# A change to a kernel

A Trainium2 kernel in Tile. Each change is traced through the code before it is run; then its result is given, and at the end why.

## The inputs

From the reference program:

~~~python
D_MODEL = 1024
BATCH = 1
SEQ = 2048
DEPTH = 1
N_META = 16
D_SSD = D_MODEL
SSD_HEAD_DIM = 64
SSD_HEADS = D_SSD // SSD_HEAD_DIM
SSD_GROUPS = 4
SSD_STATE = 128
SSD_CONV_K = 4
SSD_CHUNK = 128
SSD_CONV_DIM = D_SSD + 2 * SSD_GROUPS * SSD_STATE
GLA_HEADS = 4
GLA_DK = D_MODEL // 2
GLA_DV = D_MODEL
GLA_HEAD_K = GLA_DK // GLA_HEADS
GLA_HEAD_V = GLA_DV // GLA_HEADS
GLA_GATE_RANK = 16
GLA_GATE_TEMP = 16.0
GLA_CHUNK = 64
N_BRANCH = 2
D_BRANCH = D_MODEL
IN_WIDTHS = (
    D_SSD,
    SSD_CONV_DIM,
    SSD_HEADS,
    GLA_DK,
    GLA_DK,
    GLA_DV,
    GLA_DV,
    GLA_GATE_RANK,
    N_BRANCH * D_MODEL,
)
N_IN = sum(IN_WIDTHS)
EPS = 1e-6
kernel_name = "hybrid_ssd_gla_gated_merge"
_drawn_inputs = setup_inputs
def setup_inputs(seed: int = 0) -> dict:
    key = jax.random.key(seed)
    ks = jax.random.split(key, 16)
    f32 = jnp.float32
    nrm = jax.random.normal
    x = nrm(ks[0], (BATCH, SEQ, D_MODEL), f32)
    meta_tokens = nrm(ks[1], (N_META, D_MODEL), f32)
    norm_w = 1.0 + 0.02 * nrm(ks[2], (DEPTH, D_MODEL), f32)
    w_in = nrm(ks[3], (DEPTH, D_MODEL, N_IN), f32) * D_MODEL ** -0.5
    conv_w = nrm(ks[4], (DEPTH, SSD_CONV_K, SSD_CONV_DIM), f32) * SSD_CONV_K ** -0.5
    conv_b = 0.02 * nrm(ks[5], (DEPTH, SSD_CONV_DIM), f32)
    dt_init = jnp.exp(jax.random.uniform(ks[6], (DEPTH, SSD_HEADS), f32,
                                         minval=math.log(1e-3), maxval=math.log(1e-1)))
    dt_bias = dt_init + jnp.log(-jnp.expm1(-dt_init))
    a_log = jnp.log(jax.random.uniform(ks[7], (DEPTH, SSD_HEADS), f32, minval=1.0, maxval=16.0))
    d_skip = 1.0 + 0.1 * nrm(ks[8], (DEPTH, SSD_HEADS), f32)
    ssd_norm_w = 1.0 + 0.02 * nrm(ks[9], (DEPTH, D_SSD), f32)
    gla_gate_w2 = nrm(ks[10], (DEPTH, GLA_GATE_RANK, GLA_DK), f32) * GLA_GATE_RANK ** -0.5
    gla_gate_b = 0.5 * nrm(ks[11], (DEPTH, GLA_DK), f32)
    gla_norm_w = 1.0 + 0.02 * nrm(ks[12], (DEPTH, GLA_HEAD_V), f32)
    w_branch = nrm(ks[13], (DEPTH, N_BRANCH, D_BRANCH, D_MODEL), f32) * D_BRANCH ** -0.5
    w_out = nrm(ks[14], (DEPTH, D_MODEL, D_MODEL), f32) * D_MODEL ** -0.5
    final_norm_w = 1.0 + 0.02 * nrm(ks[15], (D_MODEL,), f32)
    return {"x": x, "meta_tokens": meta_tokens, "norm_w": norm_w, "w_in": w_in,
            "conv_w": conv_w, "conv_b": conv_b, "dt_bias": dt_bias, "a_log": a_log,
            "d_skip": d_skip, "ssd_norm_w": ssd_norm_w, "gla_gate_w2": gla_gate_w2,
            "gla_gate_b": gla_gate_b, "gla_norm_w": gla_norm_w, "w_branch": w_branch,
            "w_out": w_out, "final_norm_w": final_norm_w}
def setup_inputs(seed=0):
    import zlib
    import numpy as np
    out = dict(_drawn_inputs(seed))
    spreads = {}
    factors = {'norm_w': 3.013,
     'conv_b': 19.448,
     'ssd_norm_w': 200.0,
     'gla_norm_w': 106.192,
     'final_norm_w': 23.433,
     'd_skip': 62.073}
    for name, (base, spread) in spreads.items():
        noise = np.random.default_rng([zlib.crc32(name.encode()), seed]).standard_normal(out[name].shape)
        drawn = base * np.exp(spread * noise) if base else spread * noise
        out[name] = __import__('jax').numpy.asarray(drawn.astype(out[name].dtype))
    for name, factor in factors.items():
        out[name] = (out[name] * factor).astype(out[name].dtype)
    return out
~~~

## The kernel

This version passes the check below. Parts that the changes do not touch are left out, as marked.

~~~python
from contextlib import ExitStack
import concourse.bass as bass
import concourse.tile as tile
from concourse import mybir
from concourse._compat import with_exitstack
F32 = mybir.dt.float32
F32R = mybir.dt.float32r
BF16 = mybir.dt.bfloat16
U8 = mybir.dt.uint8
AF = mybir.ActivationFunctionType
ALU = mybir.AluOpType
P = 128
D = 1024
KT = 8
META = 16
BLK = 512
NCH = BLK // P
SG = 4
GH = 4
NH = 16
EPS = 1e-6
NWR = 3
NSQ = 5
NT4 = 5
NACT = 8
NC1 = 6
LEVELS = (64, 32, 16, 8, 4, 2)
NMSK = len(LEVELS) + 1
QSCALE = 128.0 ** -0.5
ITEMP = 1.0 / 16.0
T_SSD = 0
T_GLA = 16
T_GATE = 32
@with_exitstack
def trunk_kernel(ctx: ExitStack, tc: tile.TileContext, xm, xmt, w_feat, w_tok, w_zm, w_br, w_o,
                 cf32, cmsk, pvec, fnw, hvec, gw2, out):
    nc = tc.nc
    seq = xm.shape[0] - META
    nblk = seq // BLK
    cnt = [0]
    def mk(pool, shape, dt, tag, **kw):
        cnt[0] += 1
        return pool.tile(shape, dt, tag=tag, name=f"{tag}_{cnt[0]}", **kw)
    base = ctx.enter_context(tc.tile_pool(name="base", bufs=1))
    wdram = ctx.enter_context(tc.tile_pool(name="wdram", bufs=1, space=bass.MemoryType.DRAM))
    dpool = ctx.enter_context(tc.tile_pool(name="dpool", bufs=2, space=bass.MemoryType.DRAM))
    mhalf = base.tile([P, 4], F32, name="mhalf")
    nc.vector.memset(mhalf, -0.5)
    def left(name):
        return wdram.tile([P, BLK], F32, tag=name, name=name, bufs=1)
    u_left = [[left(f"u_{b}_{kt}") for kt in range(KT)] for b in range(nblk)]
    y_left = [[[left(f"y{n}_{b}_{kt}") for kt in range(KT)] for b in range(nblk)] for n in range(2)]
    HB = BLK // 2
    UNIT = 2 * BLK
    nsb = seq // UNIT
    def make_sums(pool, tag, nb, braw, sums, j, c, store):
        cs = slice(c * HB, (c + 1) * HB)
        pair = [mk(pool, [P, 512], F32, tag, bufs=nb).rearrange("p (i c) -> p i c", i=2) for _ in range(2)]
        for r, (k, t) in zip((t[:, i] for t in pair for i in range(2)), ((0, 1), (0, 0), (1, 1), (1, 0))):
            nc.sync.dma_start(r, braw(4 * k + j, t)[:, cs])
        yield
        (b12, b11), (b22, b21) = [(t[:, 0], t[:, 1]) for t in pair]
        for o, x, y in ((b11, b12, b11), (b12, b22, b12), (b22, b22, b11), (b21, b21, b22)):
            nc.gpsimd.tensor_tensor(o, x, y, op=ALU.subtract)
        yield
        for dst, src in zip(sums, pair):
            store.dma_start(dst[j][:, :, cs], src)
    def new_sums(name):
        return [[wdram.tile([P, 2, BLK], F32, tag=f"{name}_t{i}_{j}", name=f"{name}_t{i}_{j}", bufs=1)
                 for j in range(4)] for i in range(2)]
    def braw_u(s):
        return lambda k, t: u_left[2 * s + t][k]
    def braw_y(n, s):
        return lambda k, t: y_left[n][2 * s + t][k]
    def braw_o(k, t):
        return w_o[t, :, k * BLK:(k + 1) * BLK]
# ... lines 77 to 90 left out
    upool = inputs.enter_context(tc.tile_pool(name="upool", bufs=2))
    wpool = inputs.enter_context(tc.tile_pool(name="wpool", bufs=3))
    first = ctx.enter_context(ExitStack())
    def pool1(name, bufs):
        return first.enter_context(tc.tile_pool(name=name, bufs=bufs, side="right"))
    bpool, wk, sm, const = pool1("bpool", 1), pool1("wk", 2), pool1("sm", 4), pool1("const", 1)
    pj = ctx.enter_context(tc.tile_pool(name="pj", bufs=3, space=bass.MemoryType.PSUM))
    pt = ctx.enter_context(tc.tile_pool(name="pt", bufs=3, space=bass.MemoryType.PSUM))
    pc = ctx.enter_context(tc.tile_pool(name="pc", bufs=2, space=bass.MemoryType.PSUM))
    def bank(pool, tag):
        return mk(pool, [P, 512], F32, tag)
    cst = const.tile([P, 4, P], F32, name="cst")
# ... lines 103 to 105 left out
    pv = const.tile([P, 118], F32, name="pv")
# ... lines 107 to 113 left out
    ones_r = const.tile([P, P], F32R, name="ones_r")
# ... lines 115 to 118 left out
    s_ssd = const.tile([P, SG, 256], F32, name="s_ssd")
    s_gla = const.tile([P, GH, 256], F32, name="s_gla")
    tails = const.tile([P, 16, 3], F32, name="tails")
    nc.vector.memset(tails, 0.0)
    kept, unsaved = {}, []
    def load_w(key, src):
        n = src.shape[-1]
        hl = mk(wpool, [P, 2, 512], F32R, "whl", bufs=4)[:, :, :n]
        if key in kept:
            nc.sync.dma_start(hl.bitcast(F32), kept[key])
        else:
            save(2)
            raw = raws.pop(key) if key in raws else load_raw(src)
            nc.scalar.activation(hl[:, 0], raw, AF.Copy)
            nc.gpsimd.tensor_tensor(hl[:, 1], raw, hl[:, 0].bitcast(F32), op=ALU.subtract)
            kept[key] = wdram.tile([P, 2, n], F32, tag="k_" + key, name="k_" + key, bufs=1)
            unsaved.append((kept[key], hl.bitcast(F32)))
        return hl[:, 0], hl[:, 1]
    raws = {}
    def load_raw(src):
        raw = mk(wpool, [P, 512], F32, "wr", bufs=NWR)[:, :src.shape[-1]]
        nc.sync.dma_start(raw, src)
        return raw
    def save(n):
        while len(unsaved) > n:
            nc.sync.dma_start(*unsaved.pop(0))
    def accum(ps, stat, mov, first, last, **kw):
        (sh, sl), (mh, ml) = stat, mov
        nc.tensor.matmul(ps, sh, mh, start=first, stop=False, **kw)
        nc.tensor.matmul(ps, sh, ml, start=False, stop=False, **kw)
        nc.tensor.matmul(ps, sl, mh, start=False, stop=last, **kw)
    def proj_feat(key, src, segs, moving):
        pss = [bank(pj, "pj") for _ in segs]
        for half in range(2):
            h, lo = load_w(f"{key}_{half}", src[:, half * 512:(half + 1) * 512])
            for k4 in range(4):
                kt = half * 4 + k4
                cs = slice(k4 * P, (k4 + 1) * P)
                for ps, (a, n) in zip(pss, segs):
                    accum(ps[:, :n], (h[:, cs], lo[:, cs]), moving(kt, a, n), kt == 0, kt == KT - 1)
        return pss
    def proj_tok(key, src, u, starts, banks, width=256, per=2, sub=None):
        nq = KT // per
        opened = set()
        for q0 in range(0, nq, 2):
            if q0 == nq // 2:
                yield
            ws = [load_w(f"{key}_{q}", src[:, q * per * width:(q + 1) * per * width]) for q in (q0, q0 + 1)]
            for i, ((bk, ps), a) in enumerate(zip(banks, starts)):
                c0 = sub if sub is not None and i >= NCH else 0
                for k2 in range(2 * per):
                    kt = q0 * per + k2
                    h, lo = ws[k2 // per]
                    cs = slice(k2 % per * width + c0, (k2 % per + 1) * width)
                    accum(ps[:, c0:width], tuple(t[:, kt, a:a + P] for t in u),
                          (h[:, cs], lo[:, cs]), bk not in opened, kt == KT - 1, skip_group_check=True)
                    opened.add(bk)
    def halves_of(pool, tag):
        bks = [bank(pool, tag) for _ in range(2)]
        return bks, [(i // 2, bks[i // 2][:, i % 2 * 256:(i % 2 + 1) * 256]) for i in range(4)]
    def rstd_of(ssq, n, scale):
        r = mk(sm, [P, 4], F32, "rstd")
        nc.vector.tensor_scalar(r[:, :n], ssq, scale, EPS, op0=ALU.mult, op1=ALU.add)
        nc.gpsimd.tensor_tensor(r[:, :n], r[:, :n], mhalf[:, :n], op=ALU.pow)
        return r
    def split(h, lo, src):
        nc.scalar.activation(h, src, AF.Copy)
        nc.vector.tensor_tensor(lo, src, h.bitcast(F32), op=ALU.subtract)
    def load_u(b):
        m0 = META if b == 0 else 0
        row0 = META - m0 + b * BLK
        tt = m0 + BLK
        pair = mk(upool, [P, 2, KT * (META + BLK)], F32R, "u")[:, :, :KT * tt]
        uh, ul = [pair[:, i].rearrange("p (k t) -> p k t", k=KT) for i in range(2)]
        def rows_rstd(r0, n, vector=False):
            ss = mk(sm, [P, 1], F32, "ss")
            if m0:
                xt = mk(wk, [P, D], F32, "tok4", bufs=NT4)
                nc.sync.dma_start(xt[:n], xm[r0:r0 + n, :])
                if vector:
                    nc.vector.scalar_tensor_tensor(xt[:n], xt[:n], 1.0, xt[:n], op0=ALU.mult, op1=ALU.mult,
                                                   accum_out=ss[:n])
                else:
                    nc.scalar.activation(xt[:n], xt[:n], AF.Square, accum_out=ss[:n])
            else:
                s2 = mk(sm, [P, 2], F32, "ss2")
                for i in range(2):
                    xt = mk(wk, [P, META + BLK], F32, "acc")[:, :BLK]
                    nc.sync.dma_start(xt, xm[r0:r0 + n, i * BLK:(i + 1) * BLK])
                    nc.scalar.activation(xt, xt, AF.Square, accum_out=s2[:, i:i + 1])
                nc.vector.tensor_tensor(ss, s2[:, 0:1], s2[:, 1:2], op=ALU.add)
# ... lines 210 to 214 left out
        if m0:
            rm_s = rows_rstd(0, META, True)
        for c in range(NCH):
            rs.append(rows_rstd(META + b * BLK + c * P, P, c % 2))
# ... lines 219 to 251 left out
    def fetch_u(b):
        next_u[b] = yield from load_u(b)
    for _ in fetch_u(0):
        pass
    nc.sync.dma_start(cst[:, 2:], cf32[:, 2:])
    hv = const.tile([P, 2, NH], F32, name="hv")
    nc.sync.dma_start(hv, hvec)
    hcw = const.tile([P, 16, 4], F32, name="hcw")
    nc.vector.tensor_scalar(hcw, conv_w, 0.5, None, op0=ALU.mult)
    hcb = const.tile([P, 16], F32, name="hcb")
    nc.vector.tensor_scalar(hcb, conv_b, 0.5, None, op0=ALU.mult)
    hsw = const.tile([P, 8], F32, name="hsw")
    nc.vector.tensor_scalar(hsw, ssd_w, 0.5, None, op0=ALU.mult)
    hgw = const.tile([P, 2], F32, name="hgw")
    nc.vector.tensor_scalar(hgw, gla_w, 0.5, None, op0=ALU.mult)
    nega = const.tile([P, NH], F32, name="nega")
    nc.scalar.activation(nega, hv[:, 1], AF.Exp)
    nc.vector.tensor_scalar(nega, nega, -1.0, None, op0=ALU.mult)
    w2 = const.tile([48, 512], F32R, name="w2")
    msk = const.tile([P, NMSK, P], U8, name="msk")
    def late_constants():
        w2r = mk(wk, [P, META + BLK], F32, "act", bufs=NACT)[:48, :512]
        for i in range(3):
            nc.sync.dma_start(w2r[16 * i:16 * i + 16, :], gw2)
        nc.scalar.activation(w2, w2r, AF.Copy)
        nc.vector.tensor_tensor(w2[32:48], w2r[32:48], w2[32:48].bitcast(F32), op=ALU.subtract)
        mstg = mk(wk, [P, D], F32, "tok4", bufs=NT4)[:, :NMSK * P]
        nc.sync.dma_start(mstg, cmsk)
        nc.vector.tensor_copy(msk.rearrange("p l t -> p (l t)"), mstg)
    class Block:
        pass
    def new_block(b, u):
        o = Block()
        o.b, o.u = b, u
        o.m0 = META if b == 0 else 0
        o.tt = o.m0 + BLK
        o.segs_all = [(0, o.tt // 2), (o.tt // 2, o.tt // 2)] if b == 0 else [(0, BLK)]
        o.segs_real = [(o.m0, BLK)]
        o.starts = [o.m0 + c * P for c in range(NCH)]
        o.chunks = ([(0, META)] if o.m0 else []) + [(a, P) for a in o.starts]
        o.ci0 = 1 if o.m0 else 0
        o.nck = len(o.chunks)
        for nm in ("tkd", "tkc", "wde", "ecu", "dec"):
            setattr(o, nm, mk(bpool, [P, 5, NH], F32, nm, bufs=2))
        o.cumd = mk(dpool, [NH, BLK], F32, "cumd")
        o.g_all = mk(bpool, [P, GH, META + BLK], F32, "g_all")
        o.alr = mk(bpool, [P, 5, 48], F32, "alr")
        o.mov = lambda kt, a, n: tuple(t[:, kt, a:a + n] for t in u)
        return o
    def dt_chain(o, psd):
        m0, nck, ci0 = o.m0, o.nck, o.ci0
        tkd, tkc, wde, ecu, dec = o.tkd, o.tkc, o.wde, o.ecu, o.dec
        def t80(tag):
            return mk(sm, [P, 5, NH], F32, tag, bufs=1)[:, :nck]
        x = t80("dx")
        for i in range(nck):
            nc.vector.tensor_tensor(x[:, i], psd[i][:, 256:272], hv[:, 0], op=ALU.add)
            nc.scalar.activation(
                o.alr[:, i].rearrange("p (r c) -> p r c", c=16),
                psd[i][:, 272:288].unsqueeze(1).to_broadcast([P, 3, 16]), AF.Copy)
        e = t80("de")
        nc.scalar.activation(e, x, AF.Abs)
        nc.scalar.activation(e, e, AF.Exp, scale=-1.0)
        w1 = t80("dw")
        nc.vector.tensor_scalar(w1, e, 1.0, None, op0=ALU.add)
        ln = t80("dl")
        nc.scalar.activation(ln, w1, AF.Ln)
        nc.vector.scalar_tensor_tensor(e, w1, 1.0, e, op0=ALU.subtract, op1=ALU.subtract)
        nc.vector.tensor_tensor(ln, ln, e, op=ALU.subtract)
        dt = tkd[:, :nck]
        nc.vector.scalar_tensor_tensor(dt, x, 0.0, ln, op0=ALU.max, op1=ALU.add)
        nc.vector.tensor_tensor(x, dt, nega.unsqueeze(1).to_broadcast([P, nck, NH]), op=ALU.mult)
        yield
        ps = bank(pt, "pt")
        nc.tensor.matmul(ps[:, :nck * NH], tri, x.rearrange("p c h -> p (c h)"), start=True, stop=True)
        nc.vector.tensor_copy(tkc[:, :nck].rearrange("p c h -> p (c h)"), ps[:, :nck * NH])
        ps = bank(pt, "pt")
        if m0:
            nc.tensor.matmul(ps[:, :NH], ones[:META], x[:META, 0], start=True, stop=True)
        nc.tensor.matmul(ps[:, ci0 * NH:nck * NH], ones, x[:, ci0:].rearrange("p c h -> p (c h)"),
                         start=True, stop=True)
        psv = ps[:, :nck * NH].rearrange("p (c h) -> p c h", h=NH)
        nc.scalar.activation(dec[:, :nck], psv, AF.Exp)
        nc.vector.tensor_tensor(wde[:, :nck], psv, tkc[:, :nck], op=ALU.subtract)
        nc.vector.tensor_scalar(wde[:, :nck], wde[:, :nck], 0.0, None, op0=ALU.min)
        nc.scalar.activation(wde[:, :nck], wde[:, :nck], AF.Exp)
        nc.vector.tensor_tensor(wde[:, :nck], wde[:, :nck], dt, op=ALU.mult)
        nc.scalar.activation(ecu[:, :nck], tkc[:, :nck], AF.Exp)
        yield
        ps = bank(pt, "pt")
        for c in range(NCH):
            nc.tensor.transpose(ps[:NH, c * P:(c + 1) * P], tkc[:, ci0 + c], ident)
        cr = mk(wk, [P, 3 + META + BLK], F32, "cin")[:NH, :BLK]
        nc.scalar.activation(cr, ps[:NH], AF.Copy)
        nc.scalar.dma_start(o.cumd, cr)
    def gates(o):
        m0, tt, chunks, g_all = o.m0, o.tt, o.chunks, o.g_all
        ast = mk(wk, [P, META + BLK], F32R, "act", bufs=NACT)[:48, :tt]
        for a, n in ([(0, META), (m0, BLK)] if m0 else [(0, BLK)]):
            ps = bank(pt, "pt")
            for i, (ca, cn) in enumerate(chunks):
                if a <= ca < a + n:
                    nc.tensor.transpose(ps[:48, ca - a:ca - a + cn], o.alr[:cn, i], ident[:cn, :cn])
            nc.scalar.activation(ast[:, a:a + n], ps[:48, :n], AF.Copy)
            nc.vector.tensor_tensor(ast[:32, a:a + n], ps[:32, :n], ast[:32, a:a + n].bitcast(F32),
                                    op=ALU.subtract)
            nc.scalar.activation(ast[:16, a:a + n], ps[:16, :n], AF.Copy)
        yield
        for h2 in range(0, GH, 2):
            gmt = mk(wk, [P, 2, META + BLK], F32, "tok4", bufs=NT4)
            for h in (h2, h2 + 1):
                gm = gmt[:, h % 2, :tt]
                gb = gate_b[:, h:h + 1]
                for i, (a, n) in enumerate(o.segs_all):
                    ps = bank(*((pt, "pt") if i else (pj, "pj")))
                    nc.tensor.matmul(ps[:, :n], w2[:, h * P:(h + 1) * P], ast[:, a:a + n],
                                     start=True, stop=True)
                    nc.vector.tensor_scalar(gm[:, a:a + n], ps[:, :n], gb, 0.0, op0=ALU.add, op1=ALU.min)
                    nc.scalar.activation(g_all[:, h, a:a + n], ps[:, :n], AF.Abs, bias=gb)
            ga = g_all[:, h2:h2 + 2, :tt]
            nc.scalar.activation(ga, ga, AF.Exp, scale=-1.0)
            nc.scalar.activation(ga, ga, AF.Ln, bias=1.0)
            yield
            for h in (h2, h2 + 1):
                nc.vector.tensor_tensor(gmt[:, h % 2, :tt], gmt[:, h % 2, :tt], g_all[:, h, :tt], op=ALU.subtract)
                for a, n in chunks:
                    nc.vector.tensor_tensor_scan(g_all[:, h, a:a + n], ones[:, :n], gmt[:, h % 2, a:a + n], 0.0,
                                                 op0=ALU.mult, op1=ALU.add)
                yield
    def ssd_proj(o, g):
        m0, tt = o.m0, o.tt
        feats = []
        zs = mk(wk, [P, NCH, 256], F32, "tok4", bufs=NT4)
        if g == 0:
            pss = [bank(*pl) for pl in [(pj, "pj")] * 3 + [(pt, "pt")] + ([(pc, "pc")] if m0 else [])]
            yield from proj_tok("zm", w_zm, o.u, o.starts + [0] * o.ci0, list(enumerate(pss)), 288, 1, 256)
            begin(dt_chain(o, pss[NCH:] + pss[:NCH]))
            done = [(ps[:, :256], zs[:, c]) for c, ps in enumerate(pss[:NCH])]
        else:
            pss, places = halves_of(pj, "pj")
            yield from proj_tok(f"z{g}", w_tok[g], o.u, o.starts, places)
            done = [(ps, zs[:, 2 * r:2 * r + 2].rearrange("p c f -> p (c f)")) for r, ps in enumerate(pss)]
        for ps, dst in done:
            nc.scalar.activation(dst, ps, AF.Tanh, scale=0.5)
            nc.vector.scalar_tensor_tensor(dst, dst, 1.0, ps, op0=ALU.add, op1=ALU.mult)
        yield
        for j in range(4):
            ti = g * 4 + j
            pss = proj_feat(f"s{ti}", w_feat[T_SSD + ti], o.segs_all, o.mov)
            cin = mk(wk, [P, 3 + META + BLK], F32, "cin")
            acc = mk(wk, [P, META + BLK], F32, "acc")[:, :tt]
            nc.scalar.activation(cin[:, 0:3], tails[:, ti, :], AF.Copy)
            for ps, (a, n) in zip(pss, o.segs_all):
                nc.scalar.activation(cin[:, 3 + a:3 + a + n], ps[:, :n], AF.Copy)
                nc.scalar.activation(acc[:, a:a + n], ps[:, :n], AF.Identity, scale=hcw[:, ti, 3:4],
                                     bias=hcb[:, ti:ti + 1])
            nc.gpsimd.tensor_copy(tails[:, ti, :], cin[:, tt:tt + 3])
            for k in range(3):
                nc.vector.scalar_tensor_tensor(acc, cin[:, k:k + tt], hcw[:, ti, k:k + 1], acc,
                                               op0=ALU.mult, op1=ALU.add)
            f = mk(wk, [P, META + BLK], F32, "act", bufs=NACT)
            nc.scalar.activation(f[:, :tt], acc, AF.Tanh)
            nc.vector.scalar_tensor_tensor(f[:, :tt], f[:, :tt], 1.0, acc, op0=ALU.add, op1=ALU.mult)
            feats.append(f)
            yield
        begin(ssd_scan(o, g, feats, zs))
    cbs = {}
    def fetch_cb(o, g, c):
        cbs[g, c] = cb = mk(wk, [P, 4, P], F32, "cb", bufs=3)
        nc.scalar.dma_start(cb, o.cumd[4 * g:4 * g + 4, c * P:(c + 1) * P].unsqueeze(0).to_broadcast([P, 4, P]))
    def ssd_scan(o, g, feats, zs):
        m0, ci0 = o.m0, o.ci0
        tkd, tkc, wde, ecu, dec = o.tkd, o.tkc, o.wde, o.ecu, o.dec
        x0, x1, bf, cf = feats
        fetch_cb(o, g, 0)
        yield
        hs = slice(4 * g, 4 * g + 4)
        def hb(t, n):
            return t.unsqueeze(2).to_broadcast([n, 4, 64])
        if m0:
            ps = bank(pt, "pt")
            for j, f in enumerate((x0, x1, bf)):
                nc.tensor.transpose(ps[:META, j * P:(j + 1) * P], f[:, :META], ident)
            xw = mk(wk, [P, 4, 64], F32, "c1", bufs=NC1)
# ... lines 436 to 439 left out
        def meta_state():
            ps = bank(pc, "pc")
            nc.tensor.matmul(ps[:, :256], btm[:META], xw[:META].rearrange("p a c -> p (a c)"),
                             start=True, stop=True)
            nc.vector.tensor_copy(s_ssd[:, g], ps[:, :256])
# ... lines 445 to 453 left out
        held = {}
# ... lines 455 to 479 left out
        def after(c):
# ... lines 481 to 484 left out
            for h in range(4):
                nc.tensor.matmul(py[:, h * 64:(h + 1) * 64], dm[:, h], xdt[:, h], start=True, stop=True)
            nc.tensor.matmul(py[:, 256:512], cf[:, a:a + P], s_ssd[:, g], start=True, stop=True)
            pst = bank(pc, "pc")
            nc.tensor.matmul(pst[:, :256], bt, xw.rearrange("p a c -> p (a c)"), start=True, stop=True)
            sv = s_ssd[:, g].rearrange("p (h c) -> p h c", c=64)
            nc.gpsimd.tensor_tensor(sv, sv, hb(dec[:, ci, hs], P), op=ALU.mult)
            nc.vector.tensor_tensor(s_ssd[:, g], s_ssd[:, g], pst[:, :256], op=ALU.add)
            yo = mk(wk, [P, 4, 64], F32, "c1", bufs=NC1)
            nc.vector.tensor_tensor(yo, py[:, 256:512].rearrange("p (h c) -> p h c", c=64),
                                    hb(ecu[:, ci, hs], P), op=ALU.mult)
            yof = yo.rearrange("p a c -> p (a c)")
            nc.vector.tensor_tensor(yof, yof, py[:, 0:256], op=ALU.add)
            nc.vector.tensor_tensor(yof, yof, yt[:, c], op=ALU.add)
            nc.vector.tensor_tensor(yt[:, c], yof, zs[:, c], op=ALU.mult)
            jk = mk(wk, [P, 256], BF16, "junk", bufs=1)
            nc.scalar.activation(jk, yt[:, c], AF.Square, accum_out=ssq[:, c:c + 1])
# ... lines 502 to 511 left out
        yield
        r = rstd_of(ssq, 4, 1.0 / 1024)
        for c in range(NCH):
            nc.scalar.activation(yt[:, c], yt[:, c], AF.Identity, scale=r[:, c:c + 1])
        yield
        for j in range(2):
            ps = bank(pt, "pt")
            for c in range(NCH):
                nc.tensor.transpose(ps[:, c * P:(c + 1) * P], yt[:, c, j * P:(j + 1) * P], ident)
            yo = mk(wk, [P, BLK], F32, "gg", bufs=4)
            nc.scalar.activation(yo, ps, AF.Identity, scale=hsw[:, 2 * g + j:2 * g + j + 1])
            nc.scalar.dma_start(y_left[0][o.b][2 * g + j], yo)
    def gla_proj(o, h):
        m0 = o.m0
        t0 = T_GLA + 4 * h
        qs = mk(wk, [P, META + BLK], F32, "act", bufs=NACT)
        ps, = proj_feat(f"g{t0}", w_feat[t0], o.segs_real, o.mov)
        nc.scalar.activation(qs[:, :BLK], ps, AF.Copy, scale=QSCALE)
        yield
        kf = mk(wk, [P, META + BLK], F32, "act", bufs=NACT)
        for ps, (a, n) in zip(proj_feat(f"g{t0 + 1}", w_feat[t0 + 1], o.segs_all, o.mov), o.segs_all):
            nc.scalar.activation(kf[:, a:a + n], ps[:, :n], AF.Copy)
        yield
        vh = mk(wk, [P, NCH, 256], F32R, "tok4", bufs=NT4)
        vl = mk(wk, [P, NCH, 256], F32R, "tok4", bufs=NT4)
        vm = None
        pss, places = halves_of(pj, "pj")
        if m0:
            vm = mk(wk, [P, 256], F32, "c1", bufs=NC1)[:META]
            pv5 = bank(pt, "pt")
            places.append((2, pv5[:, :256]))
        yield from proj_tok(f"v{h}", w_tok[SG + h], o.u, o.starts + [0] * o.ci0, places)
        last, gs = (o.b, h) == (nblk - 1, GH - 1), []
        if last:
            begin(gla_scan(o, h, qs, kf, (vh, vl), vm, gs, True))
        if m0:
            nc.scalar.activation(vm, pv5[:META, :256], AF.Copy)
        for r, ps in enumerate(pss):
            split(*[t[:, 2 * r:2 * r + 2].rearrange("p c f -> p (c f)") for t in (vh, vl)], ps)
        yield
        for j in range(2):
            ps, = proj_feat(f"g{t0 + 2 + j}", w_feat[t0 + 2 + j], o.segs_real, o.mov)
            gg = mk(wk, [P, BLK], F32, "gg", bufs=4)
            nc.scalar.activation(gg, ps, AF.Tanh, scale=0.5)
            nc.vector.scalar_tensor_tensor(gg, gg, 1.0, ps, op0=ALU.add, op1=ALU.mult)
            gs.append(gg)
            yield
        if not last:
            begin(gla_scan(o, h, qs, kf, (vh, vl), vm, gs))
    def gla_scan(o, h, qs, kf, vt, vm, gs, last=False):
        m0, tt = o.m0, o.tt
        gf = o.g_all[:, h, :tt]
        gr = gf[:, m0:]
        q = qs[:, :BLK]
        k = kf[:, m0:tt]
        grc = gr.rearrange("p (c t) -> p c t", t=P)
        kd = mk(wk, [P, META + BLK], F32, "act", bufs=NACT)
        gl = mk(sm, [P, NCH + 1], F32, "gl")
        nc.scalar.activation(gl[:, :NCH], grc[:, :, P - 1], AF.Copy, scale=ITEMP)
        if m0:
            nc.scalar.activation(gl[:, NCH:], gf[:, META - 1:META], AF.Copy, scale=ITEMP)
            nc.scalar.activation(kd[:, :META], gf[:, :META], AF.Exp, scale=-ITEMP, bias=gl[:, NCH:])
        for c in range(NCH):
            cs = slice(m0 + c * P, m0 + (c + 1) * P)
            nc.scalar.activation(kd[:, cs], gf[:, cs], AF.Exp, scale=-ITEMP, bias=gl[:, c:c + 1])
        nc.vector.tensor_tensor(kd[:, :tt], kd[:, :tt], kf[:, :tt], op=ALU.mult)
        egl = mk(sm, [P, NCH], F32, "egl")
        nc.scalar.activation(egl, gl[:, :NCH], AF.Exp)
        qg = mk(wk, [P, META + BLK], F32, "act", bufs=NACT)[:, :BLK]
        nc.scalar.activation(qg, gr, AF.Exp, scale=ITEMP)
        nc.vector.tensor_tensor(qg, qg, q, op=ALU.mult)
        xa = mk(wk, [P, 2, P], F32, "c1", bufs=NC1)
        kqs = {}
        def level_in(half):
            nb = BLK // (2 * half)
            npc = P // (2 * half)
            def view(t):
                return t.rearrange("p (b two h) -> p b two h", two=2, h=half)
            def view5(t):
                return t.rearrange("p (r o b two h) -> p r o b two h", o=2, b=npc, two=2, h=half)
# ... lines 592 to 604 left out
        def level_out(half):
            kq = kqs.pop(half)
            ps = bank(pc, "pc")
            for r in range(2):
                nc.tensor.matmul(ps[:, r * P:(r + 1) * P], kq[:, 2 * r * P:(2 * r + 1) * P],
                                 kq[:, (2 * r + 1) * P:(2 * r + 2) * P], start=True, stop=True)
            pv2 = ps[:, :256].rearrange("p (r t) -> p r t", t=P)
            if half == 64:
                nc.scalar.activation(xa, pv2, AF.Copy)
            else:
                mi = msk[:, LEVELS.index(half)].unsqueeze(1).to_broadcast([P, 2, P])
                nc.vector.copy_predicated(xa, mi, pv2)
# ... lines 617 to 624 left out
        def turn_keys():
            ps = bank(pt, "pt")
            for c in range(NCH):
                nc.tensor.transpose(ps[:, c * P:(c + 1) * P], kd[:, m0 + c * P:m0 + (c + 1) * P], ident)
            kdt.extend(mk(wk, [P, NCH, P], F32R, "kdt", bufs=2) for _ in range(2))
            split(*[t.rearrange("p c t -> p (c t)") for t in kdt], ps)
# ... lines 631 to 648 left out
        def halves(t):
            return t.rearrange("p (r o b two) -> p r o b two", o=2, b=P // 2, two=2)
# ... lines 651 to 687 left out
        ps = bank(pt, "pt")
# ... lines 689 to 711 left out
        for j in range(2):
            ps = bank(pt, "pt")
            for c in range(NCH):
                nc.tensor.transpose(ps[:, c * P:(c + 1) * P], ot[:, c, j * P:(j + 1) * P], ident)
            nc.vector.scalar_tensor_tensor(gs[j], ps, hgw[:, j:j + 1], gs[j], op0=ALU.mult, op1=ALU.mult)
        yield
        for j in range(2):
            nc.scalar.dma_start(y_left[1][o.b][2 * h + j], gs[j])
    running, begun = [], []
    def begin(gen):
        begun.append(gen)
    def step():
        running.extend(begun)
        begun.clear()
        for gen in list(running):
            if next(gen, running) is running:
                running.remove(gen)
    def beside_unit(key):
        for j in range(4):
            for c in range(2):
                yield from make_sums(wpool, "wr", NWR, *sums[key], j, c, nc.scalar)
                yield
    ordered = ExitStack()
    ordered.enter_context(tc.manual_schedule(engines={mybir.EngineType.PE, mybir.EngineType.SP}))
    for b in range(nblk):
        o = new_block(b, next_u[b])
        for i in range(SG + GH):
            if (b, i) in beside:
                begin(beside_unit(beside[b, i]))
            if i == 1:
                begin(gates(o))
            if i == SG and b + 1 < nblk:
                begin(fetch_u(b + 1))
            for n, _ in enumerate(ssd_proj(o, i) if i < SG else gla_proj(o, i - SG)):
                step()
                if (b, i, n) == (0, 0, 1):
                    late_constants()
        save(0)
    inputs.close()
    def pool2(name, bufs, **kw):
        return ctx.enter_context(tc.tile_pool(name=name, bufs=bufs, reuse_waits="tile", **kw))
    bpl = {p: pool2(f"bops{p}", 4) for p in (1, 2)}
    rpl = pool2("raws", 1)
    apl = pool2("aops", 6)
    bt_raws = {"early": (rpl, "br0", 2)}
    g_left = [[left(f"g_{b}_{i}") for i in range(16)] for b in range(nblk)]
    p_left = [[left(f"p_{b}_{d}") for d in range(KT)] for b in range(nblk)]
    m_left = [[wdram.tile([P, 4, BLK], F32, tag=f"m_{b}_{j}", name=f"m_{b}_{j}", bufs=1) for j in range(2)]
              for b in range(nblk)]
    class Stage:
        def __init__(self, name, key, npairs, araw, fetch, use):
            self.name, self.npairs, self.araw, self.fetch, self.use = name, npairs, araw, fetch, use
            self.braw, self.sums = sums[key]
            self.b, self.braws, self.a, self.araws, self.ps, self.snap = {}, {}, {}, {}, {}, {}
        def load_b(self, p, j):
            src = {1: lambda j: self.braw(j, 0), 2: lambda j: self.braw(4 + j, 0), 3: lambda j: self.braw(4 + j, 1),
                   4: lambda j: self.sums[1][j][:, 1], 5: lambda j: self.sums[0][j][:, 1],
                   6: lambda j: self.sums[1][j][:, 0], 7: lambda j: self.sums[0][j][:, 0]}[p]
            pool, tag, nb = bt_raws.get("all") or bt_raws["early"]
            raw = self.braws[p, j] = mk(pool, [P, BLK], F32, tag, bufs=nb)
            nc.sync.dma_start(raw, src(j))
        def prep_b(self, p, j):
            raw = self.braws[p, j]
            t = mk(bpl[p], [P, 2, BLK], F32R, f"b{p}")
            nc.scalar.activation(t[:, 0], raw, AF.Copy)
            nc.vector.tensor_tensor(t[:, 1], raw, t[:, 0].bitcast(F32), op=ALU.subtract)
            self.b[p, j] = t
        def load_a(self, n):
            def raw(i, j):
                t = mk(rpl, [P, 4, P], F32, "ar", bufs=8)
                nc.sync.dma_start(t, self.araw(n, i, j))
                return t
            self.araws[n] = [raw(0, 0), raw(1, 0), raw(1, 1), raw(0, 1)]
            self.a[n] = {1: self.araws[n][0], 2: self.araws[n][3]}
        def sum_a(self, n):
            a11, a21, a22, a12 = self.araws.pop(n)
            s1, s2, s4 = [mk(rpl, [P, 4, P], F32, "as", bufs=6) for _ in range(3)]
            nc.gpsimd.tensor_tensor(s1, a21, a22, op=ALU.add)
            nc.gpsimd.tensor_tensor(s2, s1, a11, op=ALU.subtract)
            nc.gpsimd.tensor_tensor(a21, a11, a21, op=ALU.subtract)
            nc.gpsimd.tensor_tensor(s4, a12, s2, op=ALU.subtract)
            self.a[n].update({3: s4, 4: a22, 5: s1, 6: s2, 7: a21})
        def prep_a(self, n, p):
            src = self.a[n][p]
            t = mk(apl, [P, 2, 4, P], F32R, "a")
            nc.scalar.activation(t[:, 0], src, AF.Copy)
            nc.vector.tensor_tensor(t[:, 1], src, t[:, 0].bitcast(F32), op=ALU.subtract)
            self.a[n][p] = t
# ... lines 800 to 817 left out
    DONE = {2: (0, 0), 5: (1, 1), 4: (1, 0), 3: (0, 1)}
    stores = []
    def store(dst, src):
        stores.append((dst, src))
    def io():
        return mk(opl, [P, BLK], F32, "io", bufs=8)
    def total(ps, snap):
        if snap is None:
            return ps
        nc.vector.tensor_tensor(snap, snap, ps, op=ALU.add)
        return snap
    def gate_stage(s):
        def use(n, i, t, ps, snap):
            x = total(ps, snap)
            th = io() if snap is None else snap
            nc.scalar.activation(th, x, AF.Tanh, scale=0.5)
            store(g_left[2 * s + t][2 * n + i], th)
        return Stage(f"gate{s}", ("g", s), 8,
                     lambda n, i, j: w_feat[T_GATE + 2 * n + i, :, j * BLK:(j + 1) * BLK].rearrange(
                         "p (k c) -> p k c", c=P), lambda n, i, t: None, use)
    def branch_stage(s, nb):
        got = {}
        def fetch(n, i, t):
            d, b = 2 * n + i, 2 * s + t
            th = io()
            nc.sync.dma_start(th, g_left[b][nb * 8 + d])
            part = None
            if nb:
                part = io()
                nc.sync.dma_start(part, p_left[b][d])
            got[n, i, t] = th, part
        def use(n, i, t, ps, snap):
            d, b = 2 * n + i, 2 * s + t
            th, part = got.pop((n, i, t))
            x = total(ps, snap)
            nc.vector.scalar_tensor_tensor(th, th, 1.0, x, op0=ALU.add, op1=ALU.mult)
            if nb == 0:
                store(p_left[b][d], th)
            else:
                nc.vector.tensor_tensor(part, part, th, op=ALU.add)
                store(m_left[b][d // 4][:, d % 4], part)
# ... lines 859 to 863 left out
        def fetch(n, i, t):
            r0 = (2 * n + i) * P
            r = res[n, i, t] = io()
            nc.sync.dma_start(r, xm[META + r0:META + r0 + P, t * BLK:(t + 1) * BLK])
            if t and len(fns) < 2:
                for hf in range(2):
                    fns.append(mk(opl, [P, BLK], F32, "br", bufs=5))
                    nc.sync.dma_start(fns[hf], fnw[:, hf * BLK:(hf + 1) * BLK].to_broadcast([P, BLK]))
# ... lines 872 to 897 left out
    PS = (1, 2, 6, 7, 5, 3, 4)
# ... lines 899 to 904 left out
    NEARLY = 4
    order[:NEARLY] = [(stages[0], n, p) for n in range(2) for p in (1, 2)]
    AHEAD, LOAD = 5, 9
    todo = {}
    def at(pos, fn):
        pos = max(pos, -1)
        todo.setdefault(int(pos // 1), []).append((pos, fn))
    def load_sum_a(st, n):
        st.load_a(n)
        st.sum_a(n)
# ... lines 915 to 928 left out
    for key, st in zip(late, (stages[0], stages[-4])):
        i, end = begins[stages.index(st)] + 9, begins[stages.index(st) + 1] - 16
        for j in range(4):
            for c in range(2):
                def begin_sums(key=key, j=j, c=c, pos=i + (end - i) * (2 * j + c) / 8):
                    def gen():
                        yield from make_sums(opl, "io", 8, *sums[key], j, c, nc.scalar)
                    g = gen()
                    for k in range(3):
                        at(pos + 2 * k, lambda: next(g, None))
                begin_sums()
    def run(i):
        for _, fn in sorted(todo.get(i, []), key=lambda e: e[0]):
            fn()
    def flush(due):
        for dst, src in due:
            nc.scalar.dma_start(dst, src)
    st = stages[0]
    def b_ops(p, js):
        for j in js:
            st.load_b(p, j)
            st.prep_b(p, j)
# ... lines 951 to 968 left out
    first.close()
    bpl.update({p: pool2(f"bops{p}", 4, side="right") for p in (6, 7, 5, 3, 4)})
    opl, spl = pool2("outs", 1, side="right"), pool2("small", 4, side="right")
    bt_raws["all"] = opl, "br", 5
    with tc.manual_schedule(engines={mybir.EngineType.SP}):
        run(-1)
        for i, (st, n, p) in enumerate(order):
            if i >= 2:
                due, stores[:] = stores[:], []
# ... lines 978 to 982 left out
def _layout(inputs):
    import numpy as np
    x = np.asarray(inputs["x"])[0]
    xm = np.concatenate([np.asarray(inputs["meta_tokens"]), x], axis=0)
    w_in = np.asarray(inputs["w_in"])[0]
    f = w_in.dtype
    def tiles(w, width):
        n = w.shape[1] // width
        t = w.reshape(KT, P, n, width).transpose(2, 1, 0, 3)
        return np.ascontiguousarray(t.reshape(n, P, KT * width))
    o_z, o_xs, o_b, o_c, o_dt = 0, 1024, 2048, 2560, 3072
    o_q, o_k, o_v, o_g, o_a, o_m = 3088, 3600, 4112, 5136, 6160, 6176
    def cols(o, n):
        return w_in[:, o:o + n]
    feat = []
    for g in range(SG):
        feat += [cols(o_xs + g * 256, 256), cols(o_b + g * P, P), cols(o_c + g * P, P)]
    for h in range(GH):
        feat += [cols(o_q + h * P, P), cols(o_k + h * P, P), cols(o_g + h * 256, 256)]
    feat += [cols(o_m, 2048)]
    w_zm = tiles(np.concatenate([cols(o_z, 256), cols(o_dt, 16), cols(o_a, 16)], axis=1), 288)[0]
    w_feat = tiles(np.concatenate(feat, axis=1), P)
    w_tok = tiles(np.concatenate([cols(o_z, 1024), cols(o_v, 1024)], axis=1), 256)
    wb = np.asarray(inputs["w_branch"])[0]
    w_br = np.concatenate([tiles(wb[0], P), tiles(wb[1], P)], axis=0)
    w_o = tiles(np.asarray(inputs["w_out"])[0], 512)
    idx = np.arange(P)
    cf32 = np.zeros((P, 4, P), f)
    cf32[:, 0] = np.eye(P)
    cf32[:, 1] = idx[None, :] >= idx[:, None]
    row, col = idx[:, None], idx[None, :]
    cf32[:, 2] = col > row
    cf32[:, 3] = col < row
    cmsk = np.zeros((P, NMSK, P), f)
    cmsk[:, 0] = np.eye(P)
    for i, h in enumerate(LEVELS + (1,)):
        if i:
            cmsk[:, i] = (row // (2 * h) == col // (2 * h)) & (row // h != col // h)
    def pcol(v):
        return v.reshape(-1, P).T
    cw = np.asarray(inputs["conv_w"])[0]
    cb = np.asarray(inputs["conv_b"])[0]
    order = []
    for g in range(SG):
        order += [2 * g, 2 * g + 1, 8 + g, 12 + g]
    cw_t = cw.reshape(4, 16, P)[:, order].transpose(2, 1, 0).reshape(P, 64)
    cb_t = cb.reshape(16, P)[order].T
    d_skip = np.broadcast_to(np.asarray(inputs["d_skip"])[0][None], (P, NH))
    pvec = np.concatenate([pcol(np.asarray(inputs["norm_w"])[0]), cw_t, cb_t,
                           pcol(np.asarray(inputs["ssd_norm_w"])[0]), pcol(np.asarray(inputs["gla_norm_w"])[0]),
                           pcol(np.asarray(inputs["gla_gate_b"])[0]), d_skip], axis=1)
    hvec = np.stack([np.asarray(inputs["dt_bias"])[0], np.asarray(inputs["a_log"])[0]])
    hvec = np.broadcast_to(hvec[None], (P, 2, NH))
    xmt = np.ascontiguousarray(xm.T.reshape(KT, P, -1).transpose(1, 0, 2))
    return {"xm": xm, "xmt": xmt, "w_feat": w_feat, "w_tok": w_tok, "w_zm": w_zm, "w_br": w_br, "w_o": w_o, "cf32": cf32, "cmsk": cmsk.reshape(P, -1),
            "pvec": pvec, "fnw": np.asarray(inputs["final_norm_w"])[None], "hvec": hvec,
            "gw2": np.asarray(inputs["gla_gate_w2"])[0]}
def kernel(**inputs):
    import numpy as _np
    import concourse.bacc as _bacc
    from concourse.bass_utils import run_bass_kernel_spmd as _run
    nc = _bacc.Bacc("TRN2", target_bir_lowering=False, num_devices=1)
    arrays, args = {}, []
    for name, a in _layout(inputs).items():
        a = _np.ascontiguousarray(a)
        arrays[f"in_{name}"] = a
        args.append(nc.dram_tensor(f"in_{name}", a.shape, mybir.dt.from_np(a.dtype), kind="ExternalInput").ap())
    shape = inputs["x"].shape
    args.append(nc.dram_tensor("out_h", shape[1:], F32, kind="ExternalOutput").ap())
    with tile.TileContext(nc, schedule_with_timeline_sim=True) as tc:
        trunk_kernel(tc, *args)
    r = _run(nc, [arrays], core_ids=[0])
    return r.results[0]["out_h"].reshape(shape)
~~~

## The check

Each version is built for the chip and then run in the instruction-level simulator with its race detector on. The run must end, and the outputs must be finite and agree with the reference within bounds. A version can fail by a data race, a semaphore race, a deadlock, NaN or inf, wrong values, a read of memory that it has not written, or a refusal by the build. The simulator fills memory that was never written with NaN and refuses most reads of bytes that still belong to an earlier tile. Tile gives a tile its slot at its first write; tiles of one tag take their slots in the order in which the code first writes them, while other ready work may be reordered; a deadlock over slots is found when the kernel is built.

## Change 1, to the kernel above

~~~diff
--- before.py
+++ after.py
@@ -21,7 +21,7 @@
 EPS = 1e-6
 NWR = 3
 NSQ = 5
-NT4 = 5
+NT4 = 6
 NACT = 8
 NC1 = 6
 LEVELS = (64, 32, 16, 8, 4, 2)
@@ -32,7 +32,7 @@
 T_GLA = 16
 T_GATE = 32
 @with_exitstack
-def trunk_kernel(ctx: ExitStack, tc: tile.TileContext, xm, xmt, w_feat, w_tok, w_zm, w_br, w_o,
+def trunk_kernel(ctx: ExitStack, tc: tile.TileContext, xm, xmt, w_feat, w_pair, w_z3, w_zm, w_br, w_o,
                  cf32, cmsk, pvec, fnw, hvec, gw2, out):
     nc = tc.nc
     seq = xm.shape[0] - META
@@ -161,7 +161,7 @@
         nq = KT // per
         opened = set()
         for q0 in range(0, nq, 2):
-            if q0 == nq // 2:
+            if q0 and (q0 == nq // 2 or width == 512):
                 yield
             ws = [load_w(f"{key}_{q}", src[:, q * per * width:(q + 1) * per * width]) for q in (q0, q0 + 1)]
             for i, ((bk, ps), a) in enumerate(zip(banks, starts)):
@@ -176,6 +176,8 @@
     def halves_of(pool, tag):
         bks = [bank(pool, tag) for _ in range(2)]
         return bks, [(i // 2, bks[i // 2][:, i % 2 * 256:(i % 2 + 1) * 256]) for i in range(4)]
+    def token_banks(m0):
+        return [bank(*pl) for pl in [(pj, "pj")] * 3 + [(pt, "pt")] + ([(pc, "pc")] if m0 else [])]
     def rstd_of(ssq, n, scale):
         r = mk(sm, [P, 4], F32, "rstd")
         nc.vector.tensor_scalar(r[:, :n], ssq, scale, EPS, op0=ALU.mult, op1=ALU.add)
@@ -292,10 +294,11 @@
         o.ci0 = 1 if o.m0 else 0
         o.nck = len(o.chunks)
         for nm in ("tkd", "tkc", "wde", "ecu", "dec"):
-            setattr(o, nm, mk(bpool, [P, 5, NH], F32, nm, bufs=2))
+            setattr(o, nm, mk(bpool, [P, 5, NH], F32, nm))
         o.cumd = mk(dpool, [NH, BLK], F32, "cumd")
         o.g_all = mk(bpool, [P, GH, META + BLK], F32, "g_all")
         o.alr = mk(bpool, [P, 5, 48], F32, "alr")
+        o.gla, o.vals, o.gs = {}, {}, {}
         o.mov = lambda kt, a, n: tuple(t[:, kt, a:a + n] for t in u)
         return o
     def dt_chain(o, psd):
@@ -309,12 +312,12 @@
             nc.scalar.activation(
                 o.alr[:, i].rearrange("p (r c) -> p r c", c=16),
                 psd[i][:, 272:288].unsqueeze(1).to_broadcast([P, 3, 16]), AF.Copy)
-        e = t80("de")
+        e = wde[:, :nck]
         nc.scalar.activation(e, x, AF.Abs)
         nc.scalar.activation(e, e, AF.Exp, scale=-1.0)
-        w1 = t80("dw")
+        w1 = tkc[:, :nck]
         nc.vector.tensor_scalar(w1, e, 1.0, None, op0=ALU.add)
-        ln = t80("dl")
+        ln = dec[:, :nck]
         nc.scalar.activation(ln, w1, AF.Ln)
         nc.vector.scalar_tensor_tensor(e, w1, 1.0, e, op0=ALU.subtract, op1=ALU.subtract)
         nc.vector.tensor_tensor(ln, ln, e, op=ALU.subtract)
@@ -381,20 +384,30 @@
     def ssd_proj(o, g):
         m0, tt = o.m0, o.tt
         feats = []
-        zs = mk(wk, [P, NCH, 256], F32, "tok4", bufs=NT4)
         if g == 0:
-            pss = [bank(*pl) for pl in [(pj, "pj")] * 3 + [(pt, "pt")] + ([(pc, "pc")] if m0 else [])]
+            pss = token_banks(m0)
             yield from proj_tok("zm", w_zm, o.u, o.starts + [0] * o.ci0, list(enumerate(pss)), 288, 1, 256)
             begin(dt_chain(o, pss[NCH:] + pss[:NCH]))
-            done = [(ps[:, :256], zs[:, c]) for c, ps in enumerate(pss[:NCH])]
+            o.zs = {0: mk(wk, [P, NCH, 256], F32, "tok4", bufs=NT4)}
+            done = [(ps[:, :256], o.zs[0][:, c]) for c, ps in enumerate(pss[:NCH])]
+        elif g == 1:
+            pss = token_banks(0)
+            yield from proj_tok("z1", w_pair[0], o.u, o.starts, list(enumerate(pss)), 512, 1)
+            o.zs.update({i: mk(wk, [P, NCH, 256], F32, "tok4", bufs=NT4) for i in (1, 2)})
+            done = [(ps[:, i * 256:(i + 1) * 256], o.zs[1 + i][:, c]) for c, ps in enumerate(pss) for i in range(2)]
+        elif g == 3:
+            pss, places = halves_of(pj, "pj")
+            yield from proj_tok("z3", w_z3, o.u, o.starts, places)
+            zs = o.zs[3] = mk(wk, [P, NCH, 256], F32, "tok4", bufs=NT4)
+            done = [(ps, zs[:, 2 * r:2 * r + 2].rearrange("p c f -> p (c f)")) for r, ps in enumerate(pss)]
         else:
-            pss, places = halves_of(pj, "pj")
-            yield from proj_tok(f"z{g}", w_tok[g], o.u, o.starts, places)
-            done = [(ps, zs[:, 2 * r:2 * r + 2].rearrange("p c f -> p (c f)")) for r, ps in enumerate(pss)]
+            done = []
+        zs = o.zs[g]
         for ps, dst in done:
             nc.scalar.activation(dst, ps, AF.Tanh, scale=0.5)
             nc.vector.scalar_tensor_tensor(dst, dst, 1.0, ps, op0=ALU.add, op1=ALU.mult)
-        yield
+        if done:
+            yield
         for j in range(4):
             ti = g * 4 + j
             pss = proj_feat(f"s{ti}", w_feat[T_SSD + ti], o.segs_all, o.mov)
@@ -521,8 +534,7 @@
             yo = mk(wk, [P, BLK], F32, "gg", bufs=4)
             nc.scalar.activation(yo, ps, AF.Identity, scale=hsw[:, 2 * g + j:2 * g + j + 1])
             nc.scalar.dma_start(y_left[0][o.b][2 * g + j], yo)
-    def gla_proj(o, h):
-        m0 = o.m0
+    def gla_keys(o, h):
         t0 = T_GLA + 4 * h
         qs = mk(wk, [P, META + BLK], F32, "act", bufs=NACT)
         ps, = proj_feat(f"g{t0}", w_feat[t0], o.segs_real, o.mov)
@@ -531,24 +543,24 @@
         kf = mk(wk, [P, META + BLK], F32, "act", bufs=NACT)
         for ps, (a, n) in zip(proj_feat(f"g{t0 + 1}", w_feat[t0 + 1], o.segs_all, o.mov), o.segs_all):
             nc.scalar.activation(kf[:, a:a + n], ps[:, :n], AF.Copy)
-        yield
-        vh = mk(wk, [P, NCH, 256], F32R, "tok4", bufs=NT4)
-        vl = mk(wk, [P, NCH, 256], F32R, "tok4", bufs=NT4)
-        vm = None
-        pss, places = halves_of(pj, "pj")
-        if m0:
-            vm = mk(wk, [P, 256], F32, "c1", bufs=NC1)[:META]
-            pv5 = bank(pt, "pt")
-            places.append((2, pv5[:, :256]))
-        yield from proj_tok(f"v{h}", w_tok[SG + h], o.u, o.starts + [0] * o.ci0, places)
-        last, gs = (o.b, h) == (nblk - 1, GH - 1), []
-        if last:
-            begin(gla_scan(o, h, qs, kf, (vh, vl), vm, gs, True))
-        if m0:
-            nc.scalar.activation(vm, pv5[:META, :256], AF.Copy)
-        for r, ps in enumerate(pss):
-            split(*[t[:, 2 * r:2 * r + 2].rearrange("p c f -> p (c f)") for t in (vh, vl)], ps)
-        yield
+        o.gla[h] = [qs, kf]
+        yield
+    def gla_values(o, h):
+        m0 = o.m0
+        vs = [[mk(wk, [P, NCH, 256], F32R, "tok4", bufs=NT4) for _ in range(2)] for _ in range(2)]
+        vms = [s_gla[:META, h + i] for i in range(2)]
+        pss = token_banks(m0)
+        yield from proj_tok(f"v{h}", w_pair[1 + h // 2], o.u, o.starts + [0] * o.ci0, list(enumerate(pss)), 512, 1)
+        for c, ps in enumerate(pss[:NCH]):
+            for (vh, vl), i in zip(vs, range(2)):
+                split(vh[:, c], vl[:, c], ps[:, i * 256:(i + 1) * 256])
+        for i in range(2):
+            if m0:
+                nc.scalar.activation(vms[i], pss[NCH][:META, i * 256:(i + 1) * 256], AF.Copy)
+            o.vals[h + i] = vs[i], vms[i]
+        yield
+    def gla_out_gates(o, h, gs):
+        t0 = T_GLA + 4 * h
         for j in range(2):
             ps, = proj_feat(f"g{t0 + 2 + j}", w_feat[t0 + 2 + j], o.segs_real, o.mov)
             gg = mk(wk, [P, BLK], F32, "gg", bufs=4)
@@ -556,8 +568,20 @@
             nc.vector.scalar_tensor_tensor(gg, gg, 1.0, ps, op0=ALU.add, op1=ALU.mult)
             gs.append(gg)
             yield
-        if not last:
-            begin(gla_scan(o, h, qs, kf, (vh, vl), vm, gs))
+    def gla_proj(o, h):
+        end = o.b == nblk - 1 and h >= GH - 2
+        gs = o.gs.setdefault(h, [])
+        if not end or h == GH - 2:
+            yield from gla_keys(o, h)
+        if h % 2 == 0:
+            yield from gla_values(o, h)
+        if end and h == GH - 2:
+            begin(gla_scan(o, h, *o.gla[h], *o.vals[h], gs))
+            yield from gla_keys(o, h + 1)
+            begin(gla_scan(o, h + 1, *o.gla[h + 1], *o.vals[h + 1], o.gs.setdefault(h + 1, []), True))
+        yield from gla_out_gates(o, h, o.gs[h])
+        if not end:
+            begin(gla_scan(o, h, *o.gla[h], *o.vals[h], gs, h % 2 == 1))
     def gla_scan(o, h, qs, kf, vt, vm, gs, last=False):
         m0, tt = o.m0, o.tt
         gf = o.g_all[:, h, :tt]
@@ -738,7 +762,7 @@
         for i in range(SG + GH):
             if (b, i) in beside:
                 begin(beside_unit(beside[b, i]))
-            if i == 1:
+            if i == 2:
                 begin(gates(o))
             if i == SG and b + 1 < nblk:
                 begin(fetch_u(b + 1))
@@ -1002,7 +1026,8 @@
     feat += [cols(o_m, 2048)]
     w_zm = tiles(np.concatenate([cols(o_z, 256), cols(o_dt, 16), cols(o_a, 16)], axis=1), 288)[0]
     w_feat = tiles(np.concatenate(feat, axis=1), P)
-    w_tok = tiles(np.concatenate([cols(o_z, 1024), cols(o_v, 1024)], axis=1), 256)
+    w_pair = tiles(np.concatenate([cols(o_z + 256, 512), cols(o_v, 1024)], axis=1), 512)
+    w_z3 = tiles(cols(o_z + 768, 256), 256)[0]
     wb = np.asarray(inputs["w_branch"])[0]
     w_br = np.concatenate([tiles(wb[0], P), tiles(wb[1], P)], axis=0)
     w_o = tiles(np.asarray(inputs["w_out"])[0], 512)
@@ -1034,7 +1059,7 @@
     hvec = np.stack([np.asarray(inputs["dt_bias"])[0], np.asarray(inputs["a_log"])[0]])
     hvec = np.broadcast_to(hvec[None], (P, 2, NH))
     xmt = np.ascontiguousarray(xm.T.reshape(KT, P, -1).transpose(1, 0, 2))
-    return {"xm": xm, "xmt": xmt, "w_feat": w_feat, "w_tok": w_tok, "w_zm": w_zm, "w_br": w_br, "w_o": w_o, "cf32": cf32, "cmsk": cmsk.reshape(P, -1),
+    return {"xm": xm, "xmt": xmt, "w_feat": w_feat, "w_pair": w_pair, "w_z3": w_z3, "w_zm": w_zm, "w_br": w_br, "w_o": w_o, "cf32": cf32, "cmsk": cmsk.reshape(P, -1),
             "pvec": pvec, "fnw": np.asarray(inputs["final_norm_w"])[None], "hvec": hvec,
             "gw2": np.asarray(inputs["gla_gate_w2"])[0]}
 def kernel(**inputs):
~~~

### Trace

1. The diff in order:
   - `NT4` 5→6 (tag "tok4").
   - The signature swaps `w_tok` for `w_pair`, `w_z3`.
   - `proj_tok` yields more often at width 512.
   - `token_banks` takes 3 pj, 1 pt and, with `m0`, 1 pc.
   - The five bpool tables fall from 2 buffers to 1. The dicts `o.gla`, `o.vals`, `o.gs` are new.
   - `dt_chain` puts `e`, `w1`, `ln` in `wde`, `tkc`, `dec`.
   - `ssd_proj`: z for groups 1 and 2 is made together, z for 3 alone, and `zs` is created after the matmuls.
   - `gla_proj` is split into keys, values for two heads, and gates. `vm` moves into `s_gla`, and `last` is passed for odd heads.
   - `gates` begins at i==2.
   - `_layout` makes the new arrays.

2. Layout. `w_pair` holds z columns 256..767 and all 1024 v columns, so `tiles(...,512)` gives 3 tiles of [128, 4096]. Tile 0 is z groups 1 and 2, tile 1 is v heads 0 and 1, tile 2 is heads 2 and 3. `w_pair[1 + h // 2]` for h=0 and 2 gives 1 and 2. `w_z3` is z columns 768..1023, shape [128, 2048]. The dict order matches the signature, and no printed use of `w_tok` remains.

3. `proj_tok` at width 512, per 1: nq=8 and q0 = 0, 2, 4, 6. Each `load_w` slice is 512 wide, fitting "wr" and "whl". For q0=2: kt=2,3, `k2 // per` = 0,1, cs=0:512. At q0=6, kt=7 is last. The output is 512 fp32, which is one bank, as the Trainium skill allows for one matmul. Each bank opens once with start, so no second group clears its written bits. The two weight pairs alive fit the four "whl" slots.

4. z outputs: `ps[:, i*256:(i+1)*256]` goes to `o.zs[1+i][:, c]`. Group 2 uses `done=[]` and `o.zs[2]`, written at group 1. z3 uses the old half-bank layout: nq=4, per=2, slices of 512. Groups and columns agree.

5. `dt_chain` aliases. Does a later write destroy a live temporary? `e` (`wde`) is read by `w1`, then updated in place, then read by `ln`. `dt` goes to `tkd` from `ln` (`dec`). The real `tkc` is copied from PSUM after the last read of `w1`. `dec` is written after `ln` was read, and `wde` after `e` was read. No lifetime overlaps, and Tile tracks these accesses.

6. Single-buffered tables. Block 1 first writes them in its `dt_chain`, after its zm projection. Block 0's ssd scan of group 3 begins at the end of i=3 and has 24 steps of gla work in which to finish. Its readers precede the new writes in code order, so the slot release does not wait on later PE work.

7. Step counts. Old ssd was 6+6+6+6=24; new is 6+8+4+6=24. Old gla was 4×6=24. New is keys 2 + values 4 + gates 2 = 8 for even heads, 4 for odd heads, again 24. In the last block the counts are 10 and 2, total 12 as for the other pairs. The beside units therefore still get as many steps per block.

8. `gates` takes a pj bank. At i=1 all 3 pj are now held across yields, which would block it. It now begins at i=2, where `proj_feat` holds nothing over a yield. Its 8 calls span 4 steps of i=2 and 4 of i=3, where z3 holds two pj and one is free. It ends before i=4 takes all three. `g_all` is ready before the scans. Closed.

9. PSUM beside scans. At i=1 one pt is held, leaving 2. At i=4 in block 0 one pc is held, leaving 1 while the ssd scan of group 3 runs. Could `pst` starve? The bank of `py` is in left-out lines. The printed reads of `py` (`yo`, `yof`) do not need `pst`, and DVE is not in the manual schedule, so they can release it. Whether gla_scan takes pj is left out in part; every printed `bank` in it is pt or pc, and block 1's zm already held three pj beside a gla scan.

10. "tok4", six slots, taking one tile for `yt` and one for `ot` as a supposition, since their creation is left out. At i=1: zs0, yt0, zs1, zs2 = 4. At z3: zs1, yt1, zs2, one gmt, zs3 = 5, then yt2 = 6. At i=4: zs3, yt3 and four value tiles = 6. At i=6 the four new value tiles come after scan 0 has had 4+5 = 9 steps, the same 9 the old code gave. Scan 1 has had 5. It is the one now called with `h % 2 == 1` as `last`. What `last` shortens is in left-out lines, so this stays open without a shown fault.

11. "act", eight slots. At i=6 `qs` and `kf` of head 2 are written when scan 0 has had 4 and 5 steps, against 6 and 7 before. Scan 0's four, scan 1's four and these two would be 10, so early release of scan 0's is needed. `kd` goes after `turn_keys`; the order of the rest is left out. A cycle there is possible but not shown.

12. "gg", four slots. In blocks 0 to 2, gates of head 2 come when scan 0 has had 4+6 = 10 steps; before the change, 6+4 = 10. Gates of head 3 come when scan 1 has had 8+2 = 10. Same spacing.

13. `vm` in `s_gla[:META, h+i]`. It is written by ScalarE from PSUM after the projection, in block 0 only. The state of a head is made from the matmul that reads `vm`, so overwriting comes after that read through PSUM, and Tile orders it. In block 1 `m0` is 0 and `vms` is only a slice, never written. Nothing earlier in `s_gla` is needed in block 0.

14. `gs` lists. In the last block scan 2 begins with an empty list, filled during its steps 3 and 4. Scan 3's list is the same object by `setdefault`, filled before its steps 3 and 4. Printed uses `gs[j]` stand at the end of a scan, after levels and four chunks. `vh[:, c]` with `bitcast(F32)` is a plain [P, 256] slice, and one PSUM input per DVE operation is kept.

15. Space. "tok4" adds one slot of 4224 B (`[P, 2, META + BLK]`). The tables save 5×320 = 1600 B and the three t80 tags 960 B. Net growth is 1664 B; the total cannot be formed.

16. Weighing: values, indices, aliases and banks all close. The riskiest new access is `vm` inside `s_gla`, closed by the state being rewritten only from the PSUM product that read it. The remaining danger is a slot cycle in "tok4" or "act" at i=6. The preserved step counts speak against it in "tok4". The forecast is a pass, with deadlock as the main alternative.

Verdict before the run: it passes the check (chance of passing: 66 in 100).

### Result

The version passed the check. It also gave the right result on a Trainium2 chip.

## Why change 1 passed

A near version deadlocked:

~~~text
DeadlockException: Deadlock detected!
Tile cin_204_1542 (needed by I-1544, InstActivation from kernel.py::416) is waiting for a slot of tag 'cin' of pool 'wk' (bufs=2); all of that tag's slots are held by cin_162_1289, cin_186_1423.
Tile pj_131_1061 (needed by I-1062, InstMatmult from kernel.py::370) is waiting for a slot of tag 'pj' of pool 'pj' (bufs=3); all of that tag's slots are held by pj_101_927, pj_102_928, pj_103_929.
Tile whl_158_1227 (needed by I-1231, InstActivation from kernel.py::132) is waiting for a slot of tag 'whl' of pool 'wpool' (bufs=4); all of that tag's slots are held by whl_135_1079, whl_137_1086, whl_140_1126, whl_142_1133.
[cut]
~~~

From that version to this one:

~~~diff
--- before.py
+++ after.py
@@ -763,5 +763,5 @@
             if (b, i) in beside:
                 begin(beside_unit(beside[b, i]))
-            if i == 1:
+            if i == 2:
                 begin(gates(o))
             if i == SG and b + 1 < nblk:
~~~

The easiest place to break is the pj tag with its three slots. Group 1's projection now opens `pss = token_banks(0)`, three pj banks and one pt. It yields at q0 = 2, 4 and 6, and the banks are finished only by the q0 = 6 matmuls.

`gates` asks for a bank in its second call, through `bank(*((pt, "pt") if i else (pj, "pj")))`. Begun at i == 1, that call falls at the q0 = 4 yield. PE stands under `manual_schedule`, so the gate matmul precedes the q0 = 4 and 6 matmuls that would free the banks. The message names exactly this: pj_131, needed by the matmul I-1062, waits for a slot, while pj_101, pj_102 and pj_103 hold all three. The cin and whl waits are likely followers.

`if i == 2:` removes it. Group 2 has `done = []`, and its `proj_feat` banks are read out before each yield. The second gate pair comes in call 5, at group 3's first yield, where `halves_of` holds two pj and leaves one. Before the change, group 1 also used `halves_of`, so beginning at i == 1 was safe.

The deciding rule, a bank held until later matmuls in a fixed PE order, comes from the code and the message.

The trace in hindsight. Step 8 decided it, naming the near version's fault: "At i=1 all 3 pj are now held across yields, which would block it". Recounted: 24 steps each for the four ssd and four gla parts, 10 and 2 in the last block, 8 `gates` calls, 9 steps before head 2's value tiles, and 4224 − 1600 − 960 = 1664 B. Step 10 supposed the `yt` and `ot` tiles. Steps 10 and 11 left the "tok4" and "act" slots open, and steps 9, 13 and 14 leaned partly on left-out scan lines. The pass settles that the build finds no slot cycle and that `vm` in `s_gla` gives right values; the chip run separately gave the right result.

To carry over. When a projection comes to hold every bank of a tag across yields under a fixed PE order, list each generator stepped at those yields and check that none asks for that tag before the projection's last matmuls.
